# A change to a kernel

A Trainium2 kernel in Tile. Each change is traced through the code before it is run; then its result is given, and at the end why.

## The reference

~~~python
import jax, jax.numpy as jnp
from jax import lax
import numpy as np
D_MODEL = 1024
BATCH = 1
SEQ = 1024
DEPTH = 2
N_MIXERS = 2
N_A_LAYERS = (DEPTH + 1) // 2
N_B_LAYERS = DEPTH // 2
HGRN_EXPAND = 128
HGRN_HEADS = D_MODEL // HGRN_EXPAND
HGRN_HEAD_K = HGRN_EXPAND
HGRN_HEAD_V = D_MODEL // HGRN_HEADS
HGRN_CHUNK = 32
CONV_WIDTH = 31
D_FF = 4 * D_MODEL
DEEPNORM_ALPHA = (2.0 * DEPTH) ** 0.25
DEEPNORM_BETA = (8.0 * DEPTH) ** -0.25
LN_EPS = 1e-5
RMS_EPS = 1e-6
GATE_EPS = 1e-6
kernel_name = "hgrn2_conformer_interleaved_deepnorm"
def layer_norm(x, g, b):
    x32 = x.astype(jnp.float32)
    mu = jnp.mean(x32, axis=-1, keepdims=True)
    var = jnp.mean(jnp.square(x32 - mu), axis=-1, keepdims=True)
    y = (x32 - mu) * lax.rsqrt(var + LN_EPS) * g.astype(jnp.float32) + b.astype(jnp.float32)
    return y.astype(x.dtype)
def chunkwise_gated_recurrence(q, k, v, b):
    C = q.shape[-2]
    causal = jnp.tril(jnp.ones((C, C), dtype=bool))[:, :, None]
    def step(S, inp):
        qc, kc, vc, bc = inp
        diff = bc[..., :, None, :] - bc[..., None, :, :]
        decay = jnp.where(causal, jnp.exp(jnp.where(causal, diff, 0.0)), 0.0)
        scores = jnp.einsum('bhtd,bhsd,bhtsd->bhts', qc, kc, decay)
        o = (jnp.einsum('bhts,bhsv->bhtv', scores, vc)
             + jnp.einsum('bhtd,bhdv->bhtv', qc * jnp.exp(bc), S))
        b_last = bc[..., -1:, :]
        S = (jnp.exp(b_last)[..., 0, :, None] * S
             + jnp.einsum('bhsd,bhsv->bhdv', kc * jnp.exp(b_last - bc), vc))
        return S, o
    S0 = jnp.zeros(q.shape[1:3] + (q.shape[-1], v.shape[-1]), jnp.float32)
    _, o = lax.scan(step, S0, (q, k, v, b))
    return o
def hgrn2_mixer(h, w_in, lb, norm_g, w_out):
    B_, S_, D = h.shape
    H, dk, dv, C = HGRN_HEADS, HGRN_HEAD_K, HGRN_HEAD_V, HGRN_CHUNK
    nC = S_ // C
    proj = h @ w_in
    q, fz, v, g = jnp.split(proj, 4, axis=-1)
    q = jax.nn.silu(q.astype(jnp.float32))
    lb32 = lb.astype(jnp.float32)
    f = lb32 + (1.0 - lb32) * jax.nn.sigmoid(fz.astype(jnp.float32))
    log_f = jnp.log(jnp.maximum(f, GATE_EPS))
    k = 1.0 - f
    def to_chunks(t, d):
        return t.astype(jnp.float32).reshape(B_, nC, C, H, d).transpose(1, 0, 3, 2, 4)
    qc, kc, vc = to_chunks(q, dk), to_chunks(k, dk), to_chunks(v, dv)
    bc = jnp.cumsum(to_chunks(log_f, dk), axis=-2)
    o = chunkwise_gated_recurrence(qc, kc, vc, bc)
    o = o.transpose(1, 0, 3, 2, 4).reshape(B_, S_, H, dv)
    o = o * lax.rsqrt(jnp.mean(jnp.square(o), axis=-1, keepdims=True) + RMS_EPS)
    o = o * norm_g.astype(jnp.float32).reshape(H, dv)
    o = o.reshape(B_, S_, D) * jax.nn.silu(g.astype(jnp.float32))
    return o.astype(h.dtype) @ w_out
def conformer_conv_mixer(h, w_pw1, b_pw1, w_dw, b_dw, ln_g, ln_b, w_pw2, b_pw2):
    u = h @ w_pw1 + b_pw1
    a, gate = jnp.split(u, 2, axis=-1)
    u = a * jax.nn.sigmoid(gate)
    u = lax.conv_general_dilated(
        u, w_dw[:, None, :].astype(u.dtype), window_strides=(1,), padding=[(CONV_WIDTH - 1, 0)],
        dimension_numbers=('NWC', 'WIO', 'NWC'), feature_group_count=D_MODEL) + b_dw
    u = jax.nn.silu(layer_norm(u, ln_g, ln_b))
    return u @ w_pw2 + b_pw2
def setup_inputs(seed: int = 0) -> dict:
    key = jax.random.key(seed)
    ks = jax.random.split(key, 20)
    D, F, K = D_MODEL, D_FF, CONV_WIDTH
    beta = DEEPNORM_BETA
    def nrm(k, shape, scale):
        return jax.random.normal(k, shape, jnp.float32) * scale
    x = nrm(ks[0], (BATCH, SEQ, D), 1.0)
    ln_mix_g = 1.0 + nrm(ks[1], (DEPTH, D), 0.02)
    ln_mix_b = nrm(ks[2], (DEPTH, D), 0.02)
    ln_ffn_g = 1.0 + nrm(ks[3], (DEPTH, D), 0.02)
    ln_ffn_b = nrm(ks[4], (DEPTH, D), 0.02)
    ffn_w1 = nrm(ks[5], (DEPTH, D, F), D ** -0.5 * beta)
    ffn_w2 = nrm(ks[6], (DEPTH, F, D), F ** -0.5 * beta)
    col_scale = jnp.concatenate([jnp.ones((2 * D,), jnp.float32), jnp.full((D,), beta, jnp.float32),
                                 jnp.ones((D,), jnp.float32)])
    a_w_in = nrm(ks[7], (N_A_LAYERS, D, 4 * D), D ** -0.5) * col_scale
    a_lb_logits = nrm(ks[8], (N_A_LAYERS, D), 0.5)
    a_norm_g = 1.0 + nrm(ks[9], (N_A_LAYERS, D), 0.02)
    a_w_out = nrm(ks[10], (N_A_LAYERS, D, D), D ** -0.5 * beta)
    b_w_pw1 = nrm(ks[11], (N_B_LAYERS, D, 2 * D), D ** -0.5)
    b_b_pw1 = nrm(ks[12], (N_B_LAYERS, 2 * D), 0.02)
    b_w_dw = nrm(ks[13], (N_B_LAYERS, K, D), K ** -0.5)
    b_b_dw = nrm(ks[14], (N_B_LAYERS, D), 0.02)
    b_ln_g = 1.0 + nrm(ks[15], (N_B_LAYERS, D), 0.02)
    b_ln_b = nrm(ks[16], (N_B_LAYERS, D), 0.02)
    b_w_pw2 = nrm(ks[17], (N_B_LAYERS, D, D), D ** -0.5 * beta)
    b_b_pw2 = nrm(ks[18], (N_B_LAYERS, D), 0.02)
    return {"x": x, "ln_mix_g": ln_mix_g, "ln_mix_b": ln_mix_b, "ln_ffn_g": ln_ffn_g, "ln_ffn_b": ln_ffn_b,
            "ffn_w1": ffn_w1, "ffn_w2": ffn_w2,
            "a_w_in": a_w_in, "a_lb_logits": a_lb_logits, "a_norm_g": a_norm_g, "a_w_out": a_w_out,
            "b_w_pw1": b_w_pw1, "b_b_pw1": b_b_pw1, "b_w_dw": b_w_dw, "b_b_dw": b_b_dw,
            "b_ln_g": b_ln_g, "b_ln_b": b_ln_b, "b_w_pw2": b_w_pw2, "b_b_pw2": b_b_pw2}
def reference(x, ln_mix_g, ln_mix_b, ln_ffn_g, ln_ffn_b, ffn_w1, ffn_w2,
              a_w_in, a_lb_logits, a_norm_g, a_w_out,
              b_w_pw1, b_b_pw1, b_w_dw, b_b_dw, b_ln_g, b_ln_b, b_w_pw2, b_b_pw2):
    lb_soft = jax.nn.softmax(a_lb_logits.astype(jnp.float32), axis=0)
    lb_all = jnp.cumsum(lb_soft, axis=0) - lb_soft[0]
    for i in range(DEPTH):
        j = i // N_MIXERS
        if i % N_MIXERS == 0:
            mix = hgrn2_mixer(x, a_w_in[j], lb_all[j], a_norm_g[j], a_w_out[j])
        else:
            mix = conformer_conv_mixer(x, b_w_pw1[j], b_b_pw1[j], b_w_dw[j], b_b_dw[j],
                                       b_ln_g[j], b_ln_b[j], b_w_pw2[j], b_b_pw2[j])
        x = layer_norm(DEEPNORM_ALPHA * x + mix, ln_mix_g[i], ln_mix_b[i])
        ff = jnp.square(jax.nn.relu(x @ ffn_w1[i])) @ ffn_w2[i]
        x = layer_norm(DEEPNORM_ALPHA * x + ff, ln_ffn_g[i], ln_ffn_b[i])
    return x
_drawn_inputs = setup_inputs
def setup_inputs(seed=0):
    import zlib
    import numpy as np
    out = dict(_drawn_inputs(seed))
    spreads = {}
    factors = {'a_norm_g': 8.0,
     'b_b_pw1': 8.0,
     'b_b_dw': 7.133,
     'b_ln_g': 8.0,
     'b_ln_b': 8.0,
     'b_b_pw2': 4.16}
    for name, (base, spread) in spreads.items():
        noise = np.random.default_rng([zlib.crc32(name.encode()), seed]).standard_normal(out[name].shape)
        drawn = base * np.exp(spread * noise) if base else spread * noise
        out[name] = __import__('jax').numpy.asarray(drawn.astype(out[name].dtype))
    for name, factor in factors.items():
        out[name] = (out[name] * factor).astype(out[name].dtype)
    return out
~~~

## The kernel

This version passes the check below. Parts that the changes do not touch are left out, as marked.

~~~python
from contextlib import ExitStack
from math import prod
import concourse.bass as bass
import concourse.tile as tile
from concourse import mybir
from concourse.masks import make_identity
F32 = mybir.dt.float32
F32R = mybir.dt.float32r
I32 = mybir.dt.int32
AF = mybir.ActivationFunctionType
ALU = mybir.AluOpType
PSUM = bass.MemoryType.PSUM
P = 128
D = 1024
S = 1024
KB = D // P
H = 8
HT = 512
NTB = HT // P
TAPS = 31
PAD = TAPS - 1
NFC = 8
ALPHA = 4.0 ** 0.25
LN_EPS = 1e-5
RMS_EPS = 1e-6
GATE_EPS = 1e-6
QSCALE = 2.0**-30
# ... lines 28 to 34 stand in the diff
class Ring:
    def __init__(self, views):
        self.views, self.at = list(views), 0
    def __call__(self):
        self.at += 1
        return self.views[(self.at - 1) % len(self.views)]
class Slots:
    def __init__(self, nc, vector, slots, raws=None, spare=None, rate=0, when=()):
        self.nc, self.vector, self.slots, self.raws = nc, vector, slots, raws
        self.queue, self.todo, self.behind = [], [], []
        self.spare, self.rate, self.when, self.made = spare, rate, when, 0
    def plan(self, aps):
        self.todo.extend(aps)
    def split(self, slot, raw, c=slice(None)):
        self.nc.scalar.copy(out=slot[:, 0, c], in_=raw[:, c])
        self.vector.tensor_tensor(out=slot[:, 1, c], in0=raw[:, c], in1=slot[:, 0, c].bitcast(F32), op=ALU.subtract)
    def load(self, pieces=1):
        src, slot = self.todo.pop(0), self.slots()
        self.queue.append(slot)
        if isinstance(src, tuple):
            for i in range(2):
                self.nc.sync.dma_start(out=slot[:, i].bitcast(F32), in_=src[i])
            yield
            return
        raw = self.raws() if self.raws else slot[:, 1].bitcast(F32)
        if self.behind:
            self.nc.gpsimd.tensor_copy(out=raw[:, :1], in_=self.behind.pop())
        step = 1024 // pieces
        for i in range(pieces):
            c = slice(i * step, (i + 1) * step)
            self.nc.sync.dma_start(out=raw[:, c], in_=src[:, c])
            self.split(slot, raw, c)
            yield
        self.count(slot)
    def count(self, slot):
        if self.spare:
            self.made += 1
            if self.made in self.when and self.made * self.rate // 8 > (self.made - 1) * self.rate // 8:
                self.spare(slot[:, 1, :1].bitcast(F32))
    def ahead(self, n):
        while self.todo and len(self.queue) < n:
            for _ in self.load():
                pass
    def take(self, n=1):
        self.ahead(n)
        got, self.queue = self.queue[:n], self.queue[n:]
        return got
class Forms(Slots):
# ... lines 83 to 85 left out
    def form(self, raw):
        slot = self.slots()
        self.split(slot, raw)
        self.queue.append(slot)
        self.count(slot)
    def add(self, x, y, out=None):
        out = self.sums() if out is None else out
        self.vector.tensor_tensor(out=out, in0=x, in1=y, op=ALU.add)
        return out
    def unit(self, aps, skip=0):
        a = []
        for ap in aps:
            a.append(self.raws())
            self.nc.sync.dma_start(out=a[-1], in_=ap)
        for x in a[skip:2]:
            self.form(x)
            yield
        s1 = self.add(a[2], a[3])
        s2 = self.add(s1, a[0])
        self.form(s2)
        yield
        self.form(s1)
        yield
        s2 = self.add(s2, a[1], s2)
        self.form(self.add(a[0], a[2], a[2]))
        yield
        self.form(s2)
        yield
        self.form(a[3])
        yield
    def ahead(self, n):
        while self.todo and len(self.queue) < n:
            units = self.todo[0]
            if isinstance(units[0], tuple):
                units = self.todo[0] = [self.unit(*u) for u in units]
            if all([next(u, units) is None for u in units]):
                continue
            self.todo.pop(0)
# ... lines 124 to 133 left out
class Background:
# ... lines 135 to 149 left out
    def step(jobs):
        at = next(jobs[0], jobs)
        if at is jobs:
            jobs.pop(0)
        return at is not WAIT
# ... lines 155 to 161 left out
    def done(self):
# ... lines 163 to 172 left out
def body(ctx, tc, d, out):
    nc = tc.nc
    cst = ctx.enter_context(tc.tile_pool(name="cst", bufs=1))
    stat = ctx.enter_context(tc.tile_pool(name="stat", bufs=4))
    dram = ctx.enter_context(tc.tile_pool(name="dram", bufs=1, space=bass.MemoryType.DRAM))
    space = ctx.enter_context(tc.tile_pool(name="space", bufs=1)).ring(KBYTES * 1024)
    banks = ctx.enter_context(tc.tile_pool(name="ps", bufs=1, space=PSUM)).tile([P, 8, HT], F32, name="ps")
    edge = [0]
    def view(kb, shape, dt=F32, name="t"):
        at, top = int(kb * 1024), KBYTES * 1024
        if at < edge[0]:
            if edge[0] < top:
                space.tile([P, (top - edge[0]) // 4], F32, name="gap")
            edge[0] = 0
        if at > edge[0]:
            space.tile([P, (at - edge[0]) // 4], F32, name="gap")
        edge[0] = at + (prod(shape) + 7) // 8 * 32
        return space.tile([P, *shape], dt, name=name)
# ... lines 191 to 200 left out
    class Room:
        def __init__(self, parts, want):
            self.rings = {}
            parts = [list(p) for p in parts]
            for name, (shape, n, *dt) in sorted(want.items(), key=lambda w: -prod(w[1][0])):
                kb, at = (prod(shape) + 7) // 8 / 32, []
                for _ in range(n):
                    part = next(p for p in parts if p[1] - p[0] >= kb)
                    at.append(part[0])
                    part[0] += kb
                self.rings[name] = ring(at, shape, name, *dt)
        def __call__(self, name):
            return self.rings[name]()
# ... lines 214 to 217 left out
    rings = {"mm": bank((0, 1, 2)), "aux": bank((3, 4))}
# ... lines 219 to 222 left out
    def product(ps, parts, start=True):
        n = len(parts)
        for i, ((lh, ll), (rh, rl)) in enumerate(parts):
# ... lines 226 to 242 left out
    def wide(xt, t, ws):
        return [(two(xt, k, slice(t * P, (t + 1) * P)), two(ws[k // 2], slice((k % 2) * HT, (k % 2 + 1) * HT))) for k in range(KB)]
# ... lines 245 to 249 left out
    ident = cst.tile([P, P], F32, name="ident")
    wide_t, rows = (HT,), (NTB, P)
    XF, VS, VO = {}, {}, {}
    x00, x10, x01, x11, t6 = [view(kb, (4, HT), F32, "xr") for kb in run(112, 5, 8)]
    a0, a1, a2, a3, s7 = [view(kb, (2, 1024), F32, "vr") for kb in run(152, 5, 8)]
    vd = [[dram.tile([P, NTB, HT], F32, name=f"vd{m}{n}") for n in range(2)] for m in range(2)]
    ticks, waiting = [0], []
    def later(n, job):
        if n:
            waiting.append((ticks[0] + n, job))
        else:
            job()
    def tick(n=1):
        for _ in range(n):
            ticks[0] += 1
            for at, job in [w for w in waiting if w[0] <= ticks[0]]:
                waiting.remove((at, job))
                job()
# ... lines 268 to 274 left out
    def block_sums(name, layer, c, after=None, gap=0):
# ... lines 276 to 284 left out
        for i, part in enumerate(parts):
# ... lines 286 to 291 left out
        nc.scalar.copy(out=hi, in_=raw)
# ... lines 293 to 295 left out
    def form_v(i):
        at = {1: (80, 88), 2: (96, 104), 5: (192, 200), 6: (208, 80), 7: (192, 200), 3: (208, 184), 4: (192, 200)}[i]
        VS[i] = [view(kb, (2, 1024), F32R, "vw") for kb in at]
    def outs_v(i):
        VO[i] = [view({1: 64, 6: 144, 5: 112, 4: 136}[i] + 2 * t, wide_t, F32, "vo") for t in range(NTB)]
    def cut_x(i, raw, ks=range(4)):
        if i not in XF:
            form_x(i)
        for k in ks:
            cut(XF[i][:, 0, k], XF[i][:, 1, k], raw[:, k])
    def cut_v(i, raw):
        form_v(i)
        for j in range(2):
            cut(VS[i][j][:, 0], VS[i][j][:, 1], raw[:, j])
# ... lines 310 to 315 left out
    def v_form(i):
        return [[(two(XF[i], k, slice(t * P, (t + 1) * P)), two(VS[i][k // 2], slice((k % 2) * HT, (k % 2 + 1) * HT))) for k in range(4)] for t in range(NTB)]
    def v_out(i, t):
        ps = banks[:, 4 + t] if i in (2, 5, 3) else banks[:, t]
        o = VO[{1: 1, 2: 1, 6: 6, 3: 6, 5: 5, 7: 5, 4: 4}[i]][t]
        if i in (1, 6, 5):
            nc.scalar.copy(out=o, in_=ps)
            return
        if i == 4:
            nc.scalar.activation(o, ps, AF.Copy, scale=-1.0)
        elif i == 7:
            vector.scalar_tensor_tensor(out=o, in0=o, scalar=-1.0, in1=ps, op0=ALU.mult, op1=ALU.subtract)
        else:
            vector.tensor_tensor(out=o, in0=o, in1=ps, op=ALU.add)
        m, n = {2: (0, 0), 3: (0, 1), 7: (1, 1), 4: (1, 0)}[i]
        nc.sync.dma_start(out=vd[m][n][:, t, :], in_=o)
    def v_products(i, jobs=()):
        for t, parts in enumerate(v_form(i)):
            product(banks[:, 4 + t] if i in (2, 5, 3) else banks[:, t], parts, i in (1, 2, 5))
            v_out(i, t)
            if t < len(jobs):
                jobs[t]()
            tick(4)
    early_order = ExitStack()
    early_order.enter_context(tc.manual_schedule(engines={mybir.EngineType.DVE, mybir.EngineType.Activation}))
    for k in range(4):
        nc.sync.dma_start(out=x00[:, k], in_=d["xT"][0, :, k, :])
        nc.sync.dma_start(out=a0[:, k // 2, (k % 2) * HT : (k % 2 + 1) * HT], in_=d["wv"][0, k // 2, :, (k % 2) * HT : (k % 2 + 1) * HT])
    load_x(x10, 0, 4)
# ... lines 345 to 348 left out
    for k in range(4):
        c = slice((k % 2) * HT, (k % 2 + 1) * HT)
        cut(XF[1][:, 0, k], XF[1][:, 1, k], x00[:, k])
        cut(VS[1][k // 2][:, 0, c], VS[1][k // 2][:, 1, c], a0[:, k // 2, c])
    products([banks[:, t] for t in range(NTB)], v_form(1))
    load_x(x01, 1, 0)
    load_v(a2, 1, 0)
    load_v(a3, 1, 2)
    load_x(x11, 1, 4)
# ... lines 358 to 361 left out
    make_identity(nc, ident)
# ... lines 363 to 365 left out
    nc.gpsimd.memset(qs, QSCALE)
    def power_m_half(dst, src, n):
        nc.gpsimd.tensor_tensor(out=dst, in0=src, in1=nhalf[:, :n], op=ALU.pow)
    def add_v(out, x, y):
        for j in range(2):
            vector.tensor_tensor(out=out[:, j], in0=x[:, j], in1=y[:, j], op=ALU.add)
    def sum_v(out, i):
        for j in range(2):
            nc.sync.dma_start(out=out[:, j], in_=vsum[i, j])
    def diff(out, x, y, ks):
        for k in ks:
            vector.tensor_tensor(out=out[:, k], in0=x[:, k], in1=y[:, k], op=ALU.subtract)
    def minus(out, x, y, ks):
        for k in ks:
# ... lines 380 to 404 stand in the diff
    sum_v(s7, 0)
    sum_v(a1, 1)
    lg = par[:, LB : LB + H]
    sm = cst.tile([P, 4, H], F32, name="sm")
    lb, oml, nrm = cst.tile([P, H], F32, name="lb"), cst.tile([P, H], F32, name="oml"), cst.tile([P, H], F32, name="nrm")
    def bounds():
        vector.tensor_tensor(out=sm[:, 0], in0=lg, in1=lg, op=ALU.subtract)
        nc.scalar.activation(sm[:, 1], sm[:, 0], AF.Exp)
        vector.reciprocal(sm[:, 2], sm[:, 1])
        vector.tensor_tensor(out=sm[:, 3], in0=sm[:, 1], in1=sm[:, 2], op=ALU.mult)
# ... lines 415 to 423 stand in the diff
    zd = [dram.tile([P, H, HT], F32, name=f"zd{n}") for n in range(2)]
    fs = ring((152, 156, 128, 132), (2, HT), "fs", F32R)
    free = [view(kb, wide_t, F32, "pr") for kb in run(112, 5, 2)]
    total = view(122, wide_t, F32, "total")
    made, blocks_of, at_block, at_form = [], {}, [0], [0]
    def load_block():
        p, b = divmod(at_block[0], 4)
        if p < len(PAIRS) and free:
            at_block[0] += 1
            raw = blocks_of[p, b] = free.pop(0)
            nc.sync.dma_start(out=raw, in_=d["wp"][p, b])
    def make_form():
        p, i = divmod(at_form[0], 7)
        if p == len(PAIRS):
            return
        at_form[0] += 1
        i, b, s = ORDER[i], [blocks_of.get((p, k)) for k in range(4)], fs()
        hi, lo = s[:, 0], s[:, 1]
        def plus(out, x, y):
            vector.tensor_tensor(out=out, in0=x, in1=y, op=ALU.add)
        if i == 6:
            plus(total, b[0], b[3])
            plus(b[1], b[1], total)
        elif i == 5:
            plus(b[2], b[2], b[3])
        cut(hi, lo, total if i == 6 else b[{1: 0, 2: 1, 5: 2, 7: 0, 3: 1, 4: 3}[i]])
        if i == 2:
            plus(b[0], b[0], b[2])
        made.append(s)
# ... lines 453 to 477 stand in the diff
        mul(Q, Q, F)
        T = p1("T")
# ... lines 480 to 582 stand in the diff
            nc.scalar.activation(sg, t, AF.Sigmoid)
            vector.tensor_tensor(out=out, in0=t, in1=sg, op=ALU.mult)
        else:
            nc.scalar.activation(sg, ps, AF.Sigmoid, scale=-1.0)
            vector.scalar_tensor_tensor(out=out, in0=ps, scalar=-1.0, in1=sg, op0=ALU.mult, op1=ALU.mult)
    def settled(kind, j, m, n, t, ps=None):
        if kind == "g":
            if t is None:
                t = p1("t")
# ... lines 592 to 603 stand in the diff
                nc.scalar.activation(K, ps, AF.Sigmoid, scale=-1.0)
            nc.scalar.activation(K, K, AF.Identity, bias=lb[:, j : j + 1], scale=oml[:, j : j + 1])
    turn_of = {"z": 0, "a": 1, "b": 2}
    def pair_product(p, i, f, st):
        kind, j = PAIRS[p]
        ps = banks[:, st["banks"]["a" if i == 2 else "b" if i in (5, 3) else "z"]]
        for k in range(4):
            (lh, ll), (rh, rl) = two(f, slice(k * P, (k + 1) * P)), two(XF[i], k)
            group = {"skip_group_check": i not in (1, 2, 5)}
            tensor.matmul(ps, lh, rh, start=i in (1, 2, 5) and k == 0, stop=False, **group)
            tensor.matmul(ps, lh, rl, start=False, stop=False, **group)
            tensor.matmul(ps, ll, rh, start=False, stop=k == 3, **group)
            if k < 3:
                slot()
        if i in (1, 6, 5):
            if i == 5:
                gate_some(True)
            st[i] = p1("t")
            nc.scalar.copy(out=st[i], in_=ps)
        elif i == 2:
            vector.tensor_tensor(out=st[1], in0=st[1], in1=ps, op=ALU.add)
            settled(kind, j, 0, 0, st[1])
        elif i == 7:
            vector.scalar_tensor_tensor(out=st[5], in0=st[5], scalar=-1.0, in1=ps, op0=ALU.mult, op1=ALU.subtract)
            settled(kind, j, 1, 1, st[5])
        elif i == 3:
            vector.tensor_tensor(out=st[6], in0=st[6], in1=ps, op=ALU.add)
            settled(kind, j, 0, 1, st[6])
        else:
# ... lines 633 to 654 stand in the diff
        tick()
        pace[0] += pace[1]
        while pace[0] >= 1:
            pace[0] = pace[0] - 1 if step() else 0.0
    def gate_out(h, half):
        u, g = p1("u"), gates.pop((h, half))
        nc.sync.dma_start(out=u, in_=od[h][half])
        def rest():
            mul(u, u, g)
            nc.sync.dma_start(out=zd[half][:, h, :], in_=u)
            stored.add((h, half))
        pending.append(rest)
        later(6, lambda: pending and pending[0] is rest and pending.pop(0)())
    pending, stored = [], set()
    def gate_some(force=False):
        for h, half in sorted(gates):
            if h < H - 2:
                while force and (h, half) not in done:
                    step()
                if (h, half) in done and (force or not pending):
                    while pending:
                        pending.pop(0)()
                    gate_out(h, half)
# ... lines 678 to 684 stand in the diff
    wa.plan([d["wout"][1, i] for i in range(4)])
    def into(half, h, u):
        cut(oT[half][:, 0, h, :], oT[half][:, 1, h, :], u)
    def gated(half, hs):
        for h in hs:
            u = back[0]()
            nc.sync.dma_start(out=u, in_=zd[half][:, h, :])
            into(half, h, u)
    def tail(i):
        if i == 6:
# ... lines 695 to 704 stand in the diff
            gated(0, range(H - 2))
        elif i == 3:
            for half in range(2):
                u, g = back[0](), gates.pop((H - 2, half))
                nc.sync.dma_start(out=u, in_=od[H - 2][half])
                mul(u, u, g)
# ... lines 711 to 717 stand in the diff
        assert (H - 1, half) in done
        u, g = lastly[half], gates.pop((H - 1, half))
        mul(u, u, g)
        into(half, H - 1, u)
    for _ in range(5):
        load_block()
# ... lines 724 to 754 stand in the diff
            if (7 * p + ORDER.index(i)) % 8 == 1 and p < len(PAIRS) - 1:
                block_sums(*to_sum.pop(0), gap=12)
            gate_some()
# ... lines 758 to 774 stand in the diff
    last_head(1)
    tick(100)
    assert not waiting and not pending
    order.close()
    def split(hi, lo, ps, scale=None):
        if scale is None:
            nc.scalar.copy(out=hi, in_=ps)
            vector.tensor_tensor(out=lo, in0=ps, in1=hi.bitcast(F32), op=ALU.subtract)
        else:
            nc.scalar.activation(hi, ps, AF.Copy, scale=scale)
            vector.scalar_tensor_tensor(out=lo, in0=ps, scalar=scale, in1=hi.bitcast(F32), op0=ALU.mult, op1=ALU.subtract)
    def vec(kb, name, layer):
        t = view(kb, (D,), F32, name)
        nc.sync.dma_start(out=t, in_=d[name][layer].partition_broadcast(P))
        return t
    def gain(kb, name, layer):
        return vec(kb, f"{name}_g", layer), vec(kb + 4, f"{name}_b", layer)
    def half_stats(bs, yt, j):
        vector.bn_stats(bs[:, j], yt[:, j * HT : (j + 1) * HT])
    def rstd_of(bs):
        mv = stat.tile([P, 5], F32, tag="mv", name="mv")
        vector.bn_aggr(mv[:, 0:2], bs)
        vector.tensor_scalar(out=mv[:, 2:3], in0=mv[:, 1:2], scalar1=LN_EPS, scalar2=None, op0=ALU.add)
        power_m_half(mv[:, 3:4], mv[:, 2:3], 1)
        return mv
    def moments(yt):
        bs = stat.tile([P, 2, 6], F32, tag="bs", name="bs")
# ... lines 802 to 805 left out
    def act_norm(yt, g, b, junk, behind=None):
        if behind is not None:
            nc.gpsimd.tensor_copy(out=junk[:, :1], in_=behind)
        m = stat.tile([P, 5], F32, tag="mv", name="mv")
        nc.scalar.activation(junk, yt, AF.Copy, accum_out=m[:, 0:1])
        vector.tensor_scalar(out=m[:, 1:2], in0=m[:, 0:1], scalar1=-1.0 / D, scalar2=None, op0=ALU.mult)
        nc.scalar.activation(junk, yt, AF.Square, bias=m[:, 1:2], accum_out=m[:, 2:3])
        vector.tensor_scalar(out=m[:, 3:4], in0=m[:, 2:3], scalar1=1.0 / D, scalar2=LN_EPS, op0=ALU.mult, op1=ALU.add)
        power_m_half(m[:, 4:5], m[:, 3:4], 1)
        vector.scalar_tensor_tensor(out=yt, in0=yt, scalar=m[:, 1:2], in1=g, op0=ALU.add, op1=ALU.mult)
        vector.scalar_tensor_tensor(out=yt, in0=yt, scalar=m[:, 4:5], in1=b, op0=ALU.mult, op1=ALU.add)
    def norm(yt, g, b):
        mu, rs = moments(yt)
        vector.scalar_tensor_tensor(out=yt, in0=yt, scalar=mu, in1=g, op0=ALU.subtract, op1=ALU.mult)
        vector.scalar_tensor_tensor(out=yt, in0=yt, scalar=rs, in1=b, op0=ALU.mult, op1=ALU.add)
    def turn(yt, xt, t, k0, nk):
        for k in range(0, nk, 4):
            pt = aux()
            for j in range(4):
                tensor.transpose(pt[:, j, :], yt[:, (k0 + k + j) * P : (k0 + k + j + 1) * P], ident)
            split(xt[:, 0, k : k + 4, t * P : (t + 1) * P], xt[:, 1, k : k + 4, t * P : (t + 1) * P], pt)
# ... lines 827 to 832 left out
    ahead = [("wpw1", (j, i)) for j in range(KB) for i in (1, 0)] + [("wpw2", (n, k)) for n in range(2) for k in range(4)] + [("w1", (i,)) for i in range(13)]
    def blocks(name, layer, c):
        return [d[name][layer, c, q] for q in range(4)]
    def forms_of(x, out, only=(5, 6, 7, 4)):
        t = {i: out(i) for i in only}
        if 5 in only:
            vector.tensor_tensor(out=t[5], in0=x[0][0], in1=x[0][1], op=ALU.subtract)
            vector.scalar_tensor_tensor(out=t[6], in0=t[5], scalar=-1.0, in1=x[1][1], op0=ALU.mult, op1=ALU.subtract)
        if 7 in only:
            vector.tensor_tensor(out=t[7], in0=x[1][1], in1=x[0][1], op=ALU.subtract)
        if 4 in only:
            vector.scalar_tensor_tensor(out=t[4], in0=t[6], scalar=-1.0, in1=x[1][0], op0=ALU.mult, op1=ALU.subtract)
        return t
    rings["mm"] = bank((0, 1, 2, 5, 6, 7))
    g, b = gain(192, "ln_mix", 0)
    y = [view(160 + 16 * h, (NTB, D), F32, "y") for h in range(2)]
    for half in range(2):
        for t in range(NTB):
            nc.sync.dma_start(out=y[half][:, t], in_=d["x"][half * HT + t * P : half * HT + (t + 1) * P])
    ts, t4s = ring(run(200, 2, 2), wide_t, "t"), ring(run(212, 4, 2), wide_t, "t4")
    early = [Slots(nc, vector, slots((204,), "fw"), raws((0,))), Slots(nc, vector, slots((112, 120), "fw"), raws((96, 100)))]
    early.append(Slots(nc, vector, slots((144,), "fw"), raws((152,))))
    xf = {i: view(kb, (2, 4, HT), F32R, f"x1f{i}") for i, kb in ((6, 0), (5, 16), (3, 32), (1, 64), (2, 80), (7, 96), (4, 128))}
# ... lines 856 to 871 left out
    for half in range(2):
# ... lines 873 to 889 left out
    class Up:
# ... lines 891 to 896 left out
        def put(self, hr, m, n, t, src, scale):
            nc.scalar.activation(t, src, AF.Relu, scale=scale)
            nc.scalar.activation(hr[:, m, n], t, AF.Square)
        def settle(self, c):
            for q in range(2):
                self.first(self.of[c], q)
# ... lines 903 to 905 left out
        def form(self, c, i, f, copies=None, late=False):
            u = self.of.setdefault(c, {})
            for q in range(2):
# ... lines 909 to 920 left out
                else:
# ... lines 922 to 927 left out
                    m, n, scale = {7: (1, 1, -1.0), 3: (0, 1, 1.0)}[i]
# ... lines 929 to 937 left out
    def up_half(layer, c, half, w, st, xt):
        hr = st["hr"]()
        mine = hr if half == 0 else hr[:, :, 1]
        if half == 1:
            nc.sync.dma_start(out=hr[:, :, 0], in_=ha[c].rearrange("p (a n) -> p a n", n=256))
        for j in range(4):
# ... lines 944 to 949 left out
            at = slice(j % 2 * 4 + j // 2, j % 2 * 4 + j // 2 + 3, 2)
# ... lines 951 to 962 left out
    def down_all(y, fw, fh, after, then=None, first=None):
# ... lines 964 to 966 left out
        def one(gi, i, f, h, start=False):
# ... lines 968 to 980 left out
        for i in ORDER:
# ... lines 982 to 991 left out
            if i == 3:
                rings["aux"] = bank((4, 5))
                rows = [lambda gi=gi: after(gi // 2, 2 + gi % 2) for gi in range(4)]
# ... lines 995 to 1012 left out
    def spare(after):
        if not hold:
            return
        slot, raw = hold
        now = stat.tile([P, 2, 4], F32, tag="ss", name="ss")[:, 0, :1]
# ... lines 1018 to 1025 left out
        if ahead:
            name, at = ahead.pop(0)
# ... lines 1028 to 1049 left out
    up.ws = bank((6, 7, 3, 4))
# ... lines 1051 to 1067 left out
        for half in range(2):
# ... lines 1069 to 1147 left out
    def convolve(half, j, u, sums, other):
# ... lines 1149 to 1164 left out
        def back():
            pt = aux()
# ... lines 1167 to 1199 left out
    def finish(half):
        st = sT[half]
        def one(j):
            pt = rings["aux"]()
# ... lines 1204 to 1272 left out
        if (half, t) not in ((1, 0), (1, 1)):
# ... lines 1274 to 1285 left out
def _layout(inputs):
# ... lines 1287 to 1294 left out
    def wide(m):
        return m.reshape(4, 2, P, 2, HT).transpose(3, 0, 2, 1, 4)
# ... lines 1297 to 1340 left out
~~~

## The check

Each version is built for the chip and then run in the instruction-level simulator with its race detector on. The run must end, and the outputs must be finite and agree with the reference within bounds. A version can fail by a data race, a semaphore race, a deadlock, NaN or inf, wrong values, a read of memory that it has not written, or a refusal by the build. The simulator fills memory that was never written with NaN and refuses most reads of bytes that still belong to an earlier tile. Tile gives a tile its slot at its first write; tiles of one tag take their slots in the order in which the code first writes them, while other ready work may be reordered; a deadlock over slots is found when the kernel is built.

## Change 1, to the kernel above

~~~diff
--- before.py
+++ after.py
@@ -28,7 +28,7 @@
 NRM, LB, BPW1, BDW, CLG, CLB, TAP = 0, 8, 16, 32, 40, 48, 56
 NPAR = TAP + KB * TAPS
 KBYTES = 220
-PAIRS = [("q", 0), ("q", 1), ("q", 2), ("q", 3), ("g", 0), ("q", 4), ("q", 5), ("g", 1), ("q", 6), ("q", 7), ("g", 2), ("g", 3)]
+PAIRS = [("q", 0), ("q", 1), ("q", 2), ("q", 3), ("g", 0), ("q", 4), ("q", 5), ("q", 6), ("g", 1), ("q", 7), ("g", 2), ("g", 3)]
 NPOOL = 12
 SEQ = "P00 P01 P02 P03 P04 P05 P06 P07 P10 P11 P12 P13 N0 P14 F0 P15 S0 P16 P17 UA0 UA1 UA2 UA3 UA4 N1 UA5 F1 UA6 S1 UA7 UB0 UB1 UB2 UB3 UB4 UB5 UB6 UB7"
 ORDER = (1, 2, 6, 5, 7, 3, 4)
@@ -380,25 +380,24 @@
             vector.scalar_tensor_tensor(out=out[:, k], in0=x[:, k], scalar=-1.0, in1=y[:, k], op0=ALU.mult, op1=ALU.subtract)
     cut_x(2, x10)
     cut_v(2, a1)
+    diff(x00, x00, x01, (0,))
     for k in range(4):
-        diff(x00, x00, x01, (k,))
+        if k < 3:
+            diff(x00, x00, x01, (k + 1,))
         cut_x(5, x00, (k,))
     add_v(a2, a2, a3)
     for t in range(NTB):
         v_out(1, t)
     cut_v(5, a2)
     def x6(*ks):
-        for k in ks:
-            minus(t6, x00, x11, (k,))
-            cut_x(6, t6, (k,))
+        minus(t6, x00, x11, ks)
+        cut_x(6, t6, ks)
     def x7(*ks):
-        for k in ks:
-            diff(x01, x11, x01, (k,))
-            cut_x(7, x01, (k,))
+        diff(x01, x11, x01, ks)
+        cut_x(7, x01, ks)
     def x4(*ks):
-        for k in ks:
-            minus(x10, t6, x10, (k,))
-            cut_x(4, x10, (k,))
+        minus(x10, t6, x10, ks)
+        cut_x(4, x10, ks)
     v_products(2, [lambda: x6(0, 1), lambda: x6(2, 3), lambda: add_v(a0, a2, a0), lambda: cut_v(6, a0)])
     outs_v(5)
     assert not waiting
@@ -415,9 +414,11 @@
         vector.tensor_tensor(out=lb, in0=sm[:, 3], in1=sm[:, 3], op=ALU.subtract)
         vector.tensor_scalar(out=oml, in0=lb, scalar1=-1.0, scalar2=1.0, op0=ALU.mult, op1=ALU.add)
         vector.tensor_scalar(out=nrm, in0=par[:, NRM : NRM + H], scalar1=1.0 / QSCALE, scalar2=None, op0=ALU.mult)
-    v_products(5, [lambda: x4(0, 1), lambda: x4(2, 3), bounds])
+    v_products(5, [lambda: x7(0, 1), lambda: x7(2, 3)])
+    cut_v(7, s7)
+    x4(0, 1, 2, 3)
     outs_v(6)
-    v_products(6, [lambda: x7(0, 1), lambda: x7(2, 3), lambda: cut_v(7, s7)])
+    v_products(6, [bounds])
     v_products(7, [lambda: cut_x(3, x11, (0, 1)), lambda: cut_x(3, x11, (2, 3)), lambda: cut_v(3, a1)])
     outs_v(4)
     od = [[dram.tile([P, HT], F32, name=f"od{h}{n}") for n in range(2)] for h in range(H)]
@@ -453,25 +454,22 @@
         if i in (5, 7, 3, 4):
             free.append(b[{5: 2, 7: 0, 3: 1, 4: 3}[i]])
             load_block()
-    rps = {"pd": 3, "pe": 4, "pc": 5, "po": 6}
-    def ps1(name):
-        return banks[:, 7, :P] if name == "pst" else banks[:, rps[name]].rearrange("p (a b) -> p a b", a=NTB)
+    level_ps, out_ps = (banks[:, k : k + 2].rearrange("p k (a b) -> p (k a) b", b=P) for k in (3, 5))
+    state_ps = banks[:, 7, :P]
     count = {"at": 0}
     qk, gates, vts = {}, {}, {}
     def mul(o, a, b):
         vector.tensor_tensor(out=o, in0=a, in1=b, op=ALU.mult)
     def cutout(t, at, dims):
         return bass.AP(tensor=t.tensor, offset=t.offset + at, ap=[t.ap[0], *dims])
-    def load_values(i):
-        if i < 2 * H:
-            h, half = divmod(i, 2)
-            vts[i] = view(176, rows, F32, "v") if i == 2 * H - 1 else vs()
-            nc.sync.dma_start(out=vts[i], in_=vd[h // 4][half][:, :, h % 4 * P : (h % 4 + 1) * P])
-    def recurrence(h, half):
-        B = qk[h, half]
+    def load_values(i, at=None):
+        h, half = divmod(i, 2)
+        vts[i] = vs() if at is None else at
+        nc.sync.dma_start(out=vts[i], in_=vd[h // 4][half][:, :, h % 4 * P : (h % 4 + 1) * P])
+    def recurrence(h):
+        B = qk[h]
         Q, K = B[:, 0], B[:, 1]
-        vt = vts.pop(2 * h + half)
-        load_values(2 * h + half + 1)
+        n2 = 2 * HT
         F = p1("f")
         vector.tensor_scalar(out=F, in0=K, scalar1=GATE_EPS, scalar2=None, op0=ALU.max)
         nc.scalar.activation(K, K, AF.Identity, bias=qs, scale=-QSCALE)
@@ -480,103 +478,122 @@
         totals = {1: F}
         at = 0
         for n in (2, 4, 8, 16, 32, 64, 128):
-            totals[n] = T[:, at : at + HT // n]
-            at += HT // n
-        def grow(n):
+            totals[n] = T[:, at : at + n2 // n]
+            at += n2 // n
+        def total(n):
             t = totals[n].rearrange("p (b s) -> p s b", s=2)
             mul(totals[2 * n], t[:, 0], t[:, 1])
-            nb = HT // (2 * n)
-            o = cutout(Q, n, [[HT - n, 2], [2 * n, nb], [1, n]])
+        def scale(n):
+            nb = n2 // (2 * n)
+            o = cutout(Q, n, [[n2 - n, 2], [2 * n, nb], [1, n]])
             mul(o, o, cutout(totals[n], 0, [[1, 2], [2, nb], [0, n]]))
-        def levels(ps, a, b, n=P):
-            for s in range(0, HT, n):
-                tensor.matmul(ps[:, s // P, :], a[:, s : s + n], b[:, s : s + n], start=True, stop=True)
-        def put(i, ps):
-            vector.copy_predicated(A, mask[:, i : i + 1, :].to_broadcast([P, NTB, P]).bitcast(I32), ps)
-        grow(1)
+        def grow(n):
+            total(n)
+            scale(n)
+        def levels(a, b, n=P):
+            for s in range(0, n2, n):
+                tensor.matmul(level_ps[:, s // P, :], a[:, s : s + n], b[:, s : s + n], start=True, stop=True)
+        def put(i):
+            vector.copy_predicated(A, mask[:, i : i + 1, :].to_broadcast([P, 2 * NTB, P]).bitcast(I32), level_ps)
+        total(1)
+        yield
+        scale(1)
         grow(2)
         yield
         rt, kd = p1("rt"), p1("kd")
+        total(4)
         vector.reciprocal(rt, totals[4])
-        other, mine = [[HT - 4, 2], [8, P // 2], [1, 4]], [[HT + 4, 2], [8, P // 2], [1, 4]]
+        yield
+        other, mine = [[n2 - 4, 2], [8, P], [1, 4]], [[n2 + 4, 2], [8, P], [1, 4]]
         nc.scalar.copy(out=cutout(kd, 4, other), in_=cutout(B, 4, other))
-        mul(cutout(kd, 0, mine), cutout(B, 0, mine), cutout(rt, 0, [[1, 2], [2, P // 2], [0, 4]]))
-        yield
-        grow(4)
+        mul(cutout(kd, 0, mine), cutout(B, 0, mine), cutout(rt, 0, [[1, 2], [2, P], [0, 4]]))
+        yield
+        scale(4)
         yield
         A = at_[count["at"] % 2]
         count["at"] += 1
-        pe, pd = ps1("pe"), ps1("pd")
-        levels(pe, K, Q)
+        levels(K, Q)
         grow(8)
-        levels(pd, kd[:, 1], kd[:, 0])
-        put(1, pe)
-        put(0, pd)
-        yield
-        pc = ps1("pc")
-        levels(pc, K, Q)
-        grow(16)
+        put(1)
+        yield
+        levels(kd[:, 1], kd[:, 0])
+        put(0)
+        total(16)
+        yield
+        if h == H - 1:
+            load_values(2 * h, F[:, :HT].rearrange("p (a b) -> p a b", a=NTB))
+        levels(K, Q)
+        scale(16)
+        total(32)
         yield
         for n in (32, 64):
-            for s in range(0, HT, 2 * n):
+            for s in range(0, n2, 2 * n):
                 c, r = divmod(s, P)
-                tensor.matmul(pc[r : r + n, c, r + n : r + 2 * n], K[:, s : s + n], Q[:, s + n : s + 2 * n], start=True, stop=True)
-            grow(n)
-            yield
-        put(2, pc)
-        nk = NTB - half
-        dec = totals[P]
-        pk = ps1("pd")
+                tensor.matmul(level_ps[r : r + n, c, r + n : r + 2 * n], K[:, s : s + n], Q[:, s + n : s + 2 * n], start=True, stop=True)
+            scale(n)
+            if n == 32:
+                total(64)
+                yield
+        put(2)
+        dec = p1("dec")
+        vector.tensor_copy(out=dec, in_=totals[P])
+        yield
+        nk = 2 * NTB - 1
         for c in range(nk):
-            tensor.transpose(pk[:, c, :], K[:, c * P : (c + 1) * P], ident)
+            tensor.transpose(level_ps[:, c, :], K[:, c * P : (c + 1) * P], ident)
         kt = p1("kt")
-        nc.scalar.copy(out=kt[:, :nk], in_=pk[:, :nk])
-        yield
-        po = ps1("po")
-        state = carry.pop(h) if half else None
-        for c in range(NTB):
-            vc = vt[:, c]
+        nc.scalar.copy(out=kt[:, :nk], in_=level_ps[:, :nk])
+        yield
+        state = None
+        o, on = F.rearrange("p (a b) -> p a b", b=P), F
+        def settle(half):
+            ss = stat.tile([P, 2, 4], F32, tag="ss", name="ss")
+            sq = p1("sq")
+            for c in range(NTB):
+                nc.scalar.activation(sq[:, c * P : (c + 1) * P], out_ps[:, half * NTB + c, :], AF.Square, scale=1.0 / QSCALE, accum_out=ss[:, 0, c : c + 1])
+            vector.tensor_scalar(out=ss[:, 1], in0=ss[:, 0], scalar1=1.0 / P, scalar2=RMS_EPS, op0=ALU.mult, op1=ALU.add)
+            power_m_half(ss[:, 0], ss[:, 1], 4)
+            for c in range(NTB):
+                nc.scalar.activation(o[:, half * NTB + c], out_ps[:, half * NTB + c, :], AF.Copy, scale=ss[:, 0, c : c + 1])
+        def give(half):
+            part = slice(half * HT, (half + 1) * HT)
+            for c in range(half * NTB, half * NTB + NTB):
+                tensor.transpose(out_ps[:, c, :], o[:, c], ident)
+            nc.scalar.activation(on[:, part], out_ps[:, half * NTB : half * NTB + NTB].rearrange("p a b -> p (a b)"), AF.Copy, scale=nrm[:, h : h + 1])
+            if h == H - 1:
+                lastly[half] = on[:, part]
+            else:
+                nc.sync.dma_start(out=od[h][half], in_=on[:, part])
+            done.add((h, half))
+        if h == H - 1:
+            assert (h - 1, 1) in done
+            load_values(2 * h + 1, F[:, HT:].rearrange("p (a b) -> p a b", a=NTB))
+        for c in range(2 * NTB):
+            vc = vts[2 * h + c // NTB][:, c % NTB]
             if state is None:
-                tensor.matmul(po[:, c, :], A[:, c, :], vc, start=True, stop=True)
+                tensor.matmul(out_ps[:, c, :], A[:, c, :], vc, start=True, stop=True)
             else:
-                tensor.matmul(po[:, c, :], A[:, c, :], vc, start=True, stop=False)
-                tensor.matmul(po[:, c, :], Q[:, c * P : (c + 1) * P], state, start=False, stop=True)
-            if half == 0 or c < NTB - 1:
-                pst = ps1("pst")
-                tensor.matmul(pst, kt[:, c, :], vc, start=True, stop=True)
+                tensor.matmul(out_ps[:, c, :], A[:, c, :], vc, start=True, stop=False)
+                tensor.matmul(out_ps[:, c, :], Q[:, c * P : (c + 1) * P], state, start=False, stop=True)
+            if c < nk:
+                tensor.matmul(state_ps, kt[:, c, :], vc, start=True, stop=True)
                 new = p1("state")
                 if state is None:
-                    vector.tensor_copy(out=new, in_=pst)
+                    vector.tensor_copy(out=new, in_=state_ps)
                 else:
-                    vector.scalar_tensor_tensor(out=new, in0=state, scalar=dec[:, c : c + 1], in1=pst, op0=ALU.mult, op1=ALU.add)
+                    vector.scalar_tensor_tensor(out=new, in0=state, scalar=dec[:, c : c + 1], in1=state_ps, op0=ALU.mult, op1=ALU.add)
                 state = new
-            if c < NTB - 1:
-                yield
-        if half == 0:
-            carry[h] = state
-        yield
-        ss = stat.tile([P, 2, 4], F32, tag="ss", name="ss")
-        sq = p1("sq")
-        for c in range(NTB):
-            nc.scalar.activation(sq[:, c * P : (c + 1) * P], po[:, c, :], AF.Square, scale=1.0 / QSCALE, accum_out=ss[:, 0, c : c + 1])
-        vector.tensor_scalar(out=ss[:, 1], in0=ss[:, 0], scalar1=1.0 / P, scalar2=RMS_EPS, op0=ALU.mult, op1=ALU.add)
-        power_m_half(ss[:, 0], ss[:, 1], 4)
-        o = p1("o")
-        for c in range(NTB):
-            nc.scalar.activation(o[:, c], po[:, c, :], AF.Copy, scale=ss[:, 0, c : c + 1])
-        yield
-        yield
-        pt = ps1("pe")
-        for c in range(NTB):
-            tensor.transpose(pt[:, c, :], o[:, c], ident)
-        on = p1("u" if h == H - 1 else "on")
-        nc.scalar.activation(on, pt.rearrange("p a b -> p (a b)"), AF.Copy, scale=nrm[:, h : h + 1])
-        if h == H - 1:
-            lastly[half] = on
-        else:
-            nc.sync.dma_start(out=od[h][half], in_=on)
+            if c % NTB == NTB - 1:
+                settle(c // NTB)
+                if h < H - 2:
+                    load_values(2 * h + 2 + c // NTB)
+            if c == 6:
+                give(0)
+            yield
+        yield
+        yield
+        give(1)
     lastly = {}
-    carry = {}
     def swish(out, t, ps=None):
         sg = p1("sq")
         if ps is None:
@@ -592,12 +609,13 @@
             swish(t, t, ps)
             gates[2 * j + m, n] = t
             return
-        if (j, n) not in qk:
-            qk[j, n] = p1("qk")
+        if j not in qk:
+            qk[j] = p1("qk")
+        part = slice(n * HT, (n + 1) * HT)
         if m == 0:
-            swish(qk[j, n][:, 0], t)
+            swish(qk[j][:, 0, part], t)
         else:
-            K = qk[j, n][:, 1]
+            K = qk[j][:, 1, part]
             if ps is None:
                 nc.scalar.activation(K, t, AF.Sigmoid)
             else:
@@ -633,22 +651,21 @@
             settled(kind, j, 1, 0, None, ps)
         slot()
     recs, active, done, pace, alone = [], [], set(), [0.0, 0.0], [False]
+    LAG = 12
     def step():
-        if recs and (not active or len(active) == 1 and active[0][2] >= 7):
-            at = recs.pop(0)
-            active.append([at, recurrence(*at), 0])
+        if recs and (not active or len(active) == 1 and LAG <= active[0][2] <= LAG + 1):
+            active.append([recs[0], recurrence(recs.pop(0)), 0])
         if not active:
             return False
-        if len(active) == 1 and (recs or active[0][0] == (0, 0)):
+        if len(active) == 1 and not (active[0][0] == H - 1 and active[0][2] >= LAG):
             alone[0] = not alone[0]
             if alone[0]:
                 return True
         one = active[0]
-        if len(active) == 2 and active[0][2] - active[1][2] > 7:
+        if len(active) == 2 and active[0][2] - active[1][2] > LAG:
             one = active[1]
         one[2] += 1
         if next(one[1], one) is one:
-            done.add(one[0])
             active.remove(one)
         return True
     def slot():
@@ -678,7 +695,7 @@
         while force and pending:
             pending.pop(0)()
     oT, back = [], []
-    wb_at, wa_at, wb_raw, wa_raw = iter((152, 144, 128, 136)), iter((112, 120, 96, 104)), [], []
+    wb_at, wa_at, wb_raw, wa_raw = iter((136, 144, 152, 128)), iter((112, 120, 96, 104)), [], []
     wb = Slots(nc, vector, lambda: view(next(wb_at), (2, 1024), F32R, "wb"), lambda: wb_raw[0]())
     wa = Slots(nc, vector, lambda: view(next(wa_at), (2, 1024), F32R, "wa"), lambda: wa_raw[0]())
     wb.plan([d["wout"][0, i] for i in range(4)])
@@ -695,10 +712,9 @@
             wb_raw.append(raws((112, 116)))
             wb.ahead(1)
         elif i == 5:
-            assert (H - 2, 1) in done
-            wb.ahead(2)
             oT.extend([half_x(0, "oT"), half_x(32, "oT")])
         elif i == 7:
+            assert not any(a[0] == H - 2 and a[2] < 21 for a in active)
             wb.ahead(3)
             back.append(ring(run(64, 8, 2), wide_t, "back"))
             assert len(stored) == 2 * H - 4
@@ -711,7 +727,6 @@
                 into(half, H - 2, u)
         elif i == 4:
             wb.ahead(4)
-            last_head(0)
             wa_raw.append(raws((80, 84)))
             wa.ahead(4)
     def last_head(half):
@@ -724,31 +739,30 @@
     v_products(3, [lambda: cut_v(4, a3), make_form, make_form])
     v_products(4, [make_form])
     early_order.close()
-    fs.views += [view(kb, (2, HT), F32R, "fs") for kb in (160, 164)]
-    make_form()
+    fs.views.append(view(160, (2, HT), F32R, "fs"))
+    two_t, chunks = (2 * HT,), (2 * NTB, P)
     p1 = Room(
-        ((144, 152), (168, KBYTES)),
+        ((144, 152), (164, 172), (136, 144), (172, KBYTES)),
         {
-            "qk": ((2, HT), 6), "t": (wide_t, 4), "sq": (wide_t, 2), "at": (rows, 2), "T": (wide_t, 2),
-            "kt": (rows, 1), "o": (rows, 1), "v": (rows, 1), "on": (wide_t, 1), "u": (wide_t, 2), "mask": ((3, P), 1), "rt": ((P,), 1), "state": ((P,), 2),
+            "qk": ((2, 2 * HT), 3), "kd": ((2, 2 * HT), 1), "at": (chunks, 2), "f": (two_t, 1), "T": (two_t, 1), "kt": (chunks, 1), "t": (wide_t, 4),
+            "sq": (wide_t, 2), "u": (wide_t, 2), "mask": ((3, P), 1), "rt": ((2 * P,), 1), "state": ((P,), 2), "dec": ((2 * NTB,), 2),
         },
     )
     vs = ring((124, 126), rows, "v")
-    vs.views += p1.rings["v"].views
-    p1.rings.update(Room(((136, 144),), {"kd": ((2, HT), 1), "f": (wide_t, 2)}).rings)
     mask = p1("mask")
     at_ = [p1("at") for _ in range(2)]
     nc.sync.dma_start(out=mask, in_=d["mask"])
     for t in at_:
         nc.gpsimd.memset(t, 0.0)
-    load_values(0)
+    for i in range(2):
+        load_values(i)
     for p, (kind, j) in enumerate(PAIRS):
         st = {"banks": dict(turn_of)}
         turn_of = {"z": turn_of["a"], "a": turn_of["b"], "b": turn_of["z"]}
-        pace[1] = 240 / 308 if p else 0.0
+        pace[1] = 0.0 if p == 0 else 0.74 if p < 3 else 0.66
         for i in ORDER:
             if kind == "q" and i == 2:
-                while any(a[0][0] <= j - 3 for a in active) or recs and recs[0][0] <= j - 3:
+                while any(a[0] <= j - 3 for a in active) or recs and recs[0] <= j - 3:
                     step()
             pair_product(p, i, made.pop(0), st)
             make_form()
@@ -758,17 +772,24 @@
             if p == len(PAIRS) - 1:
                 tail(i)
         if kind == "q":
-            recs += [(j, 0), (j, 1)]
+            recs.append(j)
     ws = [wb.take(4), wa.take(4)]
     early_out = ((0, 0), (1, 0), (2, 0))
-    for (t, n), ps in zip(early_out, (banks[:, i] for i in range(3))):
-        for k, ((lh, ll), (rh, rl)) in enumerate(wide(oT[0], t, ws[n])):
-            tensor.matmul(ps, lh, rh, start=k == 0, stop=False)
-            tensor.matmul(ps, lh, rl, start=False, stop=False)
-            tensor.matmul(ps, ll, rh, start=False, stop=k == KB - 1)
-            tick()
-            if k % 2:
-                step()
+    def one_block(t, n, ps, k):
+        (lh, ll), (rh, rl) = wide(oT[0], t, ws[n])[k]
+        tensor.matmul(ps, lh, rh, start=k == 0, stop=False)
+        tensor.matmul(ps, lh, rl, start=False, stop=False)
+        tensor.matmul(ps, ll, rh, start=False, stop=k == KB - 1)
+    starts = list(zip(early_out, (banks[:, i] for i in range(3))))
+    for (t, n), ps in starts:
+        for k in range(KB - 1):
+            one_block(t, n, ps, k)
+            slot()
+    while (H - 1, 0) not in done:
+        step()
+    last_head(0)
+    for (t, n), ps in starts:
+        one_block(t, n, ps, KB - 1)
     while step():
         pass
     gated(1, range(H - 2))
~~~

### Trace

1. The hunks in order.
 - `PAIRS` swaps ("g",1) and ("q",6).
 - `x6/x7/x4` are batched; `x7` and `cut_v(7, s7)` move into or after `v_products(5)`; `x4` and `bounds` also move.
 - PSUM becomes `level_ps` (banks 3,4), `out_ps` (5,6) and `state_ps` (7).
 - `recurrence` handles a whole head of 1024 columns, with 7 carried states.
 - `qk` is keyed per head, and `step` uses `LAG = 12`.
 - `wb_at` order and the tail asserts change; `last_head(0)` moves.
 - `fs` has 5 views, one form fewer is made ahead, and `Room` is rebuilt.
 - Pace changes, and the early output blocks postpone k=7.

2. Does `Room` fit? Parts are 144–152, 164–172, 136–144 and 172–220: 73728 bytes. The wants in bytes: qk 3×8192, kd 8192, at 2×4096, f, T and kt 4096 each, t 4×2048, sq 4096, u 4096, mask 1536, rt 1024, state 1024, dec 2×32. The total is 73280, so 448 bytes remain. Greedy placement gives qk at 144, 164, 136; kd 172; at 180, 184; f 188; T 192; kt 196; t 200; sq 208; u 212; mask 216; rt 217.5; state 218.5; dec 219.5. No part is overrun.

3. Do the early moves break raw buffers? `x7` overwrites `x01` (128) after `x00` has already consumed it in the x5 difference. `x4` reads `t6` (144) before `outs_v(6)` claims 144. `cut_v(7, s7)` takes 192/200, which `VS[5]` held, and is issued after all products of 5. `VS[3]` takes 184 after `s7` is cut. `form_x` placement is left out; `XF[7]` and `XF[4]` both come after `v_products(2)`, and nothing printed shows a clash.

4. `fs`: three forms are made before the append, so form n uses view n%5. Forms 77..83 of the last pair sit at 128, 132, 160, 152, 156, 128, 132. After i==7 the 152 and 156 views are spent, and `wb` takes 136, 144, 152. After i==4 it takes 128. Three forms ahead in five views leaves none overwritten before its product.

5. Index bounds in `recurrence`. `T` needs 512+256+128+64+32+16+8 = 1016 of 1024. `kd` other: 4+1020 = 1024 starts the K plane; the last group is 4+8·127+3 = 1023. `mine` puts K at 1028. `rt` reaches 1+254 = 255 of 256. `scale(n)` starts its second plane at n2, that is, K. All are inside.

6. Order of totals: total(1), scale(1), grow(2), total(4), reciprocal, kd from the unscaled B, scale(4), levels, grow(8), put(1), kd levels, put(0), total(16), levels, scale(16), total(32), n=32, scale(32), total(64), n=64, scale(64), put(2). Each total is written before it is read, and the Q/K states at each levels call match the old ones. `level_ps` is full before every `put`. The copy spans two banks; the advanced-details page of the Trainium skill says one instruction may read several PSUM banks.

7. PSUM groups: each block in `level_ps` is a single start+stop matmul. In `out_ps`, the A matmul with start is followed directly by the Q matmul on that block, apart from `state_ps` in bank 7. The Trainium skill's PSUM page says start clears the bits of the whole bank; no other group is open in that bank then. `give(0)` at c==6 writes bank 5 while groups c=4..6 in bank 6 are already closed.

8. The single `f` buffer with two heads active. The segments count 22: 0–10 preparation, 11–18 for c=0..7, `settle(0)` in 14, `give(0)` in 17, `settle(1)` in 18, `give(1)` in 21. The next head starts at count 12 or 13. From (12,0): old 12, new 0, old 13, new 1, old 14. The new head's `F` is last read by scale(1) in its segment 1, just before `settle(0)` writes F. Starting from 13 gives the same order. This closes.

9. Other single buffers: `T` is last read in segment 9, `kt` in 17 against the next head's write in 10, when the old head is already finished. `kd`, `rt` and banks 3,4 are last used by segment 10. `dec` has two. `out_ps` is rewritten in segment 11, after the old head's 21.

10. Head 7 loads values into F. Half 0 is loaded in its segment 7, when head 6 has passed 17, so that store already has its read recorded. Half 1 is loaded in 11 under the assert that (6,1) is done; lag 12 puts head 7 near 9 or 10 when head 6 ends. `settle(0)` overwrites half 0 after c=3, the last reader, and half 1 likewise after c=7. For other heads `load_values` at c=3 and c=7 refills slots 0 and 1 just read; h=5 supplies head 6. The value slots that `wa` at 120–128 later overlaps are spent.

11. Ring `t` has four views and a g pair keeps all four. For g0, g1 and g2 its (2j,0) is forced out at its own i==5. (2j,1) must leave before the next pair's i==6, and that is not forced. The qk wait at q6 (i==2) completes head 3, so head 2 is done before g1; q7 completes head 4 before g2; q3 completes head 0 before g0. The order in `PAIRS` thus supplies what the ring needs. The rest is forced at the next i==5.

12. Do asserts or a loop catch the schedule? A pair has 28 slots. Steps: 20.7 each in p1, p2, then 18.5. Alone steps cost double, so head k reaches 12 near call 24+25k. Head 4 is wanted near 99 and queued at 97; head 7 near 174, queued at 171. Head 6 ends near 194; the i==7 assert comes near 202. Should head 7 miss its window it simply starts after head 6. Forced loops only wait on heads already queued. The margins are thin but positive; the count is approximate.

13. `wb` in 136 follows head 5; 144 follows head 6's last use of Q and K (c=7), which the assert count 21 covers. `od[6][1]` is read at i==3, with `give(1)` emitted by the estimate above.

14. Ending: three banks stay open for k=0..6, no other matmul enters banks 0–2, then `last_head(0)` writes block 7 before the last k. The loop on (H-1, 0) progresses, as head 7 is queued. `lastly[0]` is F's first half, which settle(1) and give(1) leave alone.

15. Weighing: no certain fault was met. The riskiest new access is the shared `F` across overlapping heads, closed by `if len(active) == 2 and active[0][2] - active[1][2] > LAG`. The remaining doubt is the step count at the i==7 assert and the hidden `form_x` places. The forecast is a pass.

Verdict before the run: it passes the check (chance of passing: 80 in 100).

### Result

The version passed the check. It also gave the right result on a Trainium2 chip.

## Why change 1 passed

A near version produced NaN or inf:

~~~text
NonfiniteError: dt.float32@ps_70_set+2560:[[4096, 128], [1, 128]]_acted has 13815 nonfinite elements, 84.320068359375%
~~~

From that version to this one:

~~~diff
--- before.py
+++ after.py
@@ -29,5 +29,5 @@
 NPAR = TAP + KB * TAPS
 KBYTES = 220
-PAIRS = [("q", 0), ("q", 1), ("q", 2), ("q", 3), ("g", 0), ("q", 4), ("q", 5), ("g", 1), ("q", 6), ("q", 7), ("g", 2), ("g", 3)]
+PAIRS = [("q", 0), ("q", 1), ("q", 2), ("q", 3), ("g", 0), ("q", 4), ("q", 5), ("q", 6), ("g", 1), ("q", 7), ("g", 2), ("g", 3)]
 NPOOL = 12
 SEQ = "P00 P01 P02 P03 P04 P05 P06 P07 P10 P11 P12 P13 N0 P14 F0 P15 S0 P16 P17 UA0 UA1 UA2 UA3 UA4 N1 UA5 F1 UA6 S1 UA7 UB0 UB1 UB2 UB3 UB4 UB5 UB6 UB7"
@@ -501,7 +501,4 @@
         grow(2)
         yield
-        if h == H - 1:
-            for half in range(2):
-                load_values(2 * h + half, F[:, half * HT : (half + 1) * HT].rearrange("p (a b) -> p a b", a=NTB))
         rt, kd = p1("rt"), p1("kd")
         total(4)
@@ -524,4 +521,6 @@
         total(16)
         yield
+        if h == H - 1:
+            load_values(2 * h, F[:, :HT].rearrange("p (a b) -> p a b", a=NTB))
         levels(K, Q)
         scale(16)
@@ -547,5 +546,5 @@
         yield
         state = None
-        o, on = kd[:, 0].rearrange("p (a b) -> p a b", b=P), kd[:, 1]
+        o, on = F.rearrange("p (a b) -> p a b", b=P), F
         def settle(half):
             ss = stat.tile([P, 2, 4], F32, tag="ss", name="ss")
@@ -567,4 +566,7 @@
                 nc.sync.dma_start(out=od[h][half], in_=on[:, part])
             done.add((h, half))
+        if h == H - 1:
+            assert (h - 1, 1) in done
+            load_values(2 * h + 1, F[:, HT:].rearrange("p (a b) -> p a b", a=NTB))
         for c in range(2 * NTB):
             vc = vts[2 * h + c // NTB][:, c % NTB]
@@ -652,9 +654,9 @@
     LAG = 12
     def step():
-        if recs and (not active or len(active) == 1 and active[0][2] >= LAG):
+        if recs and (not active or len(active) == 1 and LAG <= active[0][2] <= LAG + 1):
             active.append([recs[0], recurrence(recs.pop(0)), 0])
         if not active:
             return False
-        if len(active) == 1 and (recs or active[0][0] == 0):
+        if len(active) == 1 and not (active[0][0] == H - 1 and active[0][2] >= LAG):
             alone[0] = not alone[0]
             if alone[0]:
@@ -758,5 +760,5 @@
         st = {"banks": dict(turn_of)}
         turn_of = {"z": turn_of["a"], "a": turn_of["b"], "b": turn_of["z"]}
-        pace[1] = 212 / 308 if p else 0.0
+        pace[1] = 0.0 if p == 0 else 0.74 if p < 3 else 0.66
         for i in ORDER:
             if kind == "q" and i == 2:
~~~

The tightest place is scratch shared by two overlapping heads. `o, on = F.rearrange("p (a b) -> p a b", b=P), F` puts head outputs in the single `F`. This is safe because the next head starts only at `LAG <= active[0][2] <= LAG + 1`. Its `scale(1)`, the last reader of its gates in `F`, is then issued before the older head's `settle(0)` in segment 14.

The near version kept the outputs in the single `kd`. From a start at 12, the new head fills `kd` in segment 3, after the old head's segment 15, so `o` is overwritten before `give(0)` in 17. `give(0)` then writes `kd[:, 1]`, columns 0 to 511, and `settle(1)` in 18 writes `kd[:, 0]`. The new head's `levels(kd[:, 1], kd[:, 0])` in segment 6 reads them.

In the message, offset 2560 is 5 × 512, the first 128 columns of bank 5. That is `out_ps[:, 0, :]` in a `settle` activation. Likely outputs free of the 2^-30 scale, against `rt`-enlarged entries, overflowed in the Square; the message does not name the pair. The rule comes from the code: the accesses are ordered, but the contents are replaced.

With outputs in `F`, the last head's value loads had to move to segments 7 and 11, after (6,0) and (6,1) were given.

The trace in hindsight. The forecast was right. Step 8 decided it, interleaving old 12, new 0, old 13, new 1, old 14; step 9 adds that `kd` is free after segment 10. Recounted: 22 segments, 73280 of 73728 bytes, 1016 of 1024 columns in `T`. Step 15 credits only the `> LAG` line; the start window `LAG <= active[0][2] <= LAG + 1` is needed too, since a start at count 15 or later would let the new `F` fall after `settle(0)`. Step 3 rests on left-out `form_x`, and steps 12 and 13 on an approximate call count. The result settles those doubts: the asserts held and the placements did not clash.

To carry over. When a software-pipelined generator reuses single scratch for its outputs, list each segment's reads and writes of it for both active instances, at every lag the start condition allows.
